# A change to a kernel

A Trainium2 kernel in Tile. Each change is traced through the code before it is run; then its result is given, and at the end why.

## The inputs

From the reference program:

~~~python
D_MODEL = 1024
BATCH = 1
SEQ = 128
DEPTH = 1
DEC_BATCH = 1
DEC_SEQ = 512
PAST_LEN = 256
GRID_W = 64
D_MIX = D_MODEL
D_RWKV = D_MIX // 2
HEAD_A = 64
N_HEADS_A = D_RWKV // HEAD_A
D_FNET = D_MIX // 4
N_FNET_GROUPS = 4
FNET_GW = D_FNET // N_FNET_GROUPS
D_POOL = D_MIX - D_RWKV - D_FNET
POOL_WINDOWS = (2, 4, 8, 16)
POOL_GW = D_POOL // len(POOL_WINDOWS)
DECAY_LORA = 64
AAA_LORA = 64
GATE_LORA = 128
N_DIR = 2
D_FF = 4 * D_MODEL
RMS_EPS = 1e-6
GN_EPS = 64e-5
R_OFF = 0
K_OFF = R_OFF + D_RWKV
V_OFF = K_OFF + D_RWKV
WD_OFF = V_OFF + D_RWKV
AD_OFF = WD_OFF + N_DIR * DECAY_LORA
GD_OFF = AD_OFF + N_DIR * AAA_LORA
SHIFT_END = GD_OFF + GATE_LORA
F_OFF = SHIFT_END
P_OFF = F_OFF + D_FNET
D_IN = P_OFF + D_POOL
kernel_name = "hybrid_rwkv7_fnet_pool_prefix_dit_step"
F32 = jnp.float32
_drawn_inputs = setup_inputs
def setup_inputs(seed: int = 0) -> dict:
    key = jax.random.key(seed)
    ks = jax.random.split(key, 32)
    nrm = lambda k, shape, s: jax.random.normal(k, shape, F32) * s
    D = D_MODEL
    return {
        "x_prompt": nrm(ks[0], (BATCH, SEQ, D), 1.0),
        "x_sample": nrm(ks[1], (DEC_BATCH, DEC_SEQ, D), 1.0),
        "state_wkv": nrm(ks[2], (DEC_BATCH, DEPTH, N_DIR, N_HEADS_A, HEAD_A, HEAD_A), 0.5),
        "c": nrm(ks[3], (DEC_BATCH, D), 1.0),
        "c_ctx": nrm(ks[4], (D,), 1.0),
        "w_ada": nrm(ks[5], (DEPTH, D, 6 * D), 0.5 * D ** -0.5),
        "b_ada": nrm(ks[6], (DEPTH, 6 * D), 0.02),
        "norm1_g": 1.0 + nrm(ks[7], (DEPTH, D), 0.05),
        "w_in": nrm(ks[8], (DEPTH, D, D_IN), D ** -0.5),
        "mu_shift": jax.random.uniform(ks[9], (DEPTH, SHIFT_END), F32),
        "w0": jax.random.uniform(ks[10], (DEPTH, N_DIR, D_RWKV), F32, -6.0, -1.0),
        "w_up": nrm(ks[11], (DEPTH, N_DIR, DECAY_LORA, D_RWKV), 0.1 * DECAY_LORA ** -0.5),
        "a0": nrm(ks[12], (DEPTH, N_DIR, D_RWKV), 0.1),
        "a_up": nrm(ks[13], (DEPTH, N_DIR, AAA_LORA, D_RWKV), 0.1 * AAA_LORA ** -0.5),
        "g_up": nrm(ks[14], (DEPTH, GATE_LORA, D_RWKV), GATE_LORA ** -0.5),
        "k_k": 0.85 + nrm(ks[15], (DEPTH, D_RWKV), 0.05),
        "k_a": 1.0 + nrm(ks[16], (DEPTH, D_RWKV), 0.05),
        "r_k": nrm(ks[17], (DEPTH, N_HEADS_A, HEAD_A), 0.1),
        "ln_x_w": 1.0 + nrm(ks[18], (DEPTH, D_RWKV), 0.05),
        "ln_x_b": nrm(ks[19], (DEPTH, D_RWKV), 0.02),
        "w_fnet": nrm(ks[20], (DEPTH, N_FNET_GROUPS, FNET_GW, FNET_GW), FNET_GW ** -0.5),
        "w_pool": nrm(ks[21], (DEPTH, len(POOL_WINDOWS), POOL_GW, POOL_GW), POOL_GW ** -0.5),
        "pool_scale": 1.0 + nrm(ks[22], (DEPTH, D_POOL), 0.05),
        "w_out": nrm(ks[23], (DEPTH, D_MIX, D), D_MIX ** -0.5),
        "norm2_g": 1.0 + nrm(ks[24], (DEPTH, D), 0.05),
        "w_ff1": nrm(ks[25], (DEPTH, D, D_FF), D ** -0.5),
        "w_ff2": nrm(ks[26], (DEPTH, D_FF, D), D_FF ** -0.5),
        "final_norm_g": 1.0 + nrm(ks[27], (D,), 0.05),
    }
def setup_inputs(seed=0):
    import zlib
    import numpy as np
    out = dict(_drawn_inputs(seed))
    spreads = {}
    factors = {'state_wkv': 6.341,
     'w_up': 6.604,
     'ln_x_w': 8.0,
     'ln_x_b': 48.388,
     'pool_scale': 8.0,
     'norm2_g': 4.065}
    for name, (base, spread) in spreads.items():
        noise = np.random.default_rng([zlib.crc32(name.encode()), seed]).standard_normal(out[name].shape)
        drawn = base * np.exp(spread * noise) if base else spread * noise
        out[name] = __import__('jax').numpy.asarray(drawn.astype(out[name].dtype))
    for name, factor in factors.items():
        out[name] = (out[name] * factor).astype(out[name].dtype)
    return out
~~~

## The kernel

This version passes the check below. Parts that the changes do not touch are left out, as marked.

~~~python
import math
from contextlib import ExitStack
import numpy as np
import concourse.bass as bass
import concourse.bacc as bacc
import concourse.tile as tile
from concourse import mybir
from concourse.bass_utils import run_bass_kernel_spmd
F32 = mybir.dt.float32
F32R = mybir.dt.float32r
BF16 = mybir.dt.bfloat16
AF = mybir.ActivationFunctionType
ALU = mybir.AluOpType
PSUM = bass.MemoryType.PSUM
P = 128
D = 1024
KB = 8
NP_ = 128
NS = 512
NT = NP_ + NS
HB = NT // 2
C = 64
NCH = NT // C
NJ = 4
DFF = 4096
K_OFF, V_OFF, WD_OFF, AD_OFF, GD_OFF, F_OFF, P_OFF = 512, 1024, 1536, 1664, 1792, 1920, 2176
DECAY = math.exp(-0.5)
F16 = mybir.dt.float16
HR = (slice(0, 64), slice(64, 128))
FB = 0.7
FC = 0.2
ADAR = 6
DN = 256
NA = 512
UG = 4
URG = 0.5
RB = 2
NW = 4
GDP = 3
BL = 3000.0
MR = 0.15
GAP = 50.0
DGAP = 100.0
EPS = 50.0
BP = 3000.0
BE = 0.0
GE = 100.0
LATS = {a + b: 60.0 if a == b else 100.0 for a in "PVSGAD" for b in "PVSGAD"}
SL = 0.5
WB = 3
NPAD = 1
FPO = 4
TA = 4
SR = 0.5
PR = 0.7
LA = 2
LT = 4
PW = 4
DB = 0.0
DC = 0.5
RS = 1024.0
ENGS = (mybir.EngineType.PE, mybir.EngineType.DVE, mybir.EngineType.Activation, mybir.EngineType.Pool)
LEVELS = (1, 2, 4, 8, 16, 32)
GROUPS = (((0, 1), (2, 3, 4, 5), (6, 7, 8, 9)), ((0, 1), (6, 7, 8, 9), (2, 3, 4, 5)))
PV = {}
# ... lines 66 to 70 left out
NPV = _n
def constants():
# ... lines 73 to 90 left out
    def dft(n, scale):
        a = 2 * np.pi * ((np.arange(n)[:, None] * np.arange(n)[None, :]) % n) / n
        return np.cos(a) * scale, np.sin(a) * scale
# ... lines 94 to 98 left out
    c["dft_c"] = np.tile(np.concatenate([c6, -s6], 1), (2, 1)).astype(f)
    def cnt(n, w):
        t = np.arange(n)
        return (np.clip(t + w - w // 2, 0, n) - np.clip(t - w // 2, 0, n)).astype(f)
    rc = []
# ... lines 104 to 108 left out
def bc(ap, n):
    a = ap.unsqueeze(1)
    return a.broadcast_to([ap.shape[0], n, ap.shape[1]])
class Clock:
    FIXED = dict(V=68.0, S=51.0, G=155.0, P=0.0)
    RATE = dict(V=1.04, S=0.83, G=2.1, P=0.0)
    DMA = 2200.0
    BW = 180.0
    BWL = 100.0
    def __init__(self):
        self.free = dict.fromkeys("PVSGD", 0.0)
        self.done, self.used, self.slots = {}, {}, {}
        self.end = 0.0
# ... lines 122 to 136 left out
        if e == "V" and name in ("tensor_scalar", "scalar_tensor_tensor") and a[0].space != PSUM and len(a) < 4:
            return 68.0 + 0.52 * n
        if e == "G" and name != "tensor_tensor":
            return 160.0 + 0.83 * n
        return self.FIXED[e] + self.RATE[e] * n
    def tile(self, x):
        t = x.tensor
        n = t.name
        if n not in self.done:
            self.done[n] = self.used[n] = 0.0, "P"
            m = getattr(t, "tag_meta", None)
            if m is not None:
                q = self.slots.setdefault(t.cap_key, [])
                q.append(n)
                b = t.bufs or m.bufs
                if len(q) > b:
                    self.done[n] = self.used[q[-1 - b]]
        return n
    def note(self, e, name, out, a, k):
        rd = [self.tile(x) for x in list(a) + list(k.values()) if hasattr(x, "tensor")]
        outs = [self.tile(x) for x in (out, k.get("accum_out")) if x is not None]
# ... lines 158 to 161 left out
        if e in "AD":
# ... lines 163 to 166 left out
            else:
                self.free["D"] = at + b / self.BW
        else:
            t = self.free[e] = at + self.cost(e, name, out, a, k)
        for n in outs:
# ... lines 172 to 174 left out
        if e != "A":
            self.end = max(self.end, t)
        return at, t
class Timed:
    def __init__(self, clock, key, eng):
        self.clock, self.key, self.eng = clock, key, eng
    def __getattr__(self, name):
        fn = getattr(self.eng, name)
        key = dict(S="A").get(self.key, "D") if name == "dma_start" else self.key
        def call(out, *a, **k):
            self.clock.note(key, name, out, a, k)
            return fn(out, *a, **k)
        return call
class Task:
    def __init__(self, gen, clock, ready=0.0, **kw):
        self.gen, self.clock, self.ready, self.state = gen, clock, ready, None
        self.__dict__.update(kw)
    def step(self):
        c = self.clock
        c.end = self.ready
        self.state = next(self.gen, "end")
        self.ready = c.end + 50.0
        if isinstance(self.state, (int, float)):
            self.ready += self.state
        elif hasattr(self.state, "tensor"):
            self.ready = c.done[self.state.tensor.name][0] + 50.0
        return self.state != "end"
def build(nc, tc, T):
    es = ExitStack()
    DRAM = bass.MemoryType.DRAM
    clock = Clock()
    V = Timed(clock, "V", nc.vector)
    S = Timed(clock, "S", nc.scalar)
    G = Timed(clock, "G", nc.gpsimd)
    PE = Timed(clock, "P", nc.tensor)
    dma = Timed(clock, "D", nc.sync).dma_start
    mm = PE.matmul
    def pin(start):
        prev = {}
        for i in nc.cur_bb.bb.instructions[start:]:
            if i.engine in ENGS:
                if i.engine in prev:
                    tc.add_manual_dep(i, prev[i.engine], mybir.DependencyInfo(mybir.DependencyClass.NoSync, mybir.DependencyReason.DATA),
                                      reason="program order")
                prev[i.engine] = i.name
    cp = es.enter_context(tc.tile_pool(name="cp", bufs=1))
    wp = es.enter_context(tc.tile_pool(name="wp", bufs=WB))
    dp = es.enter_context(tc.tile_pool(name="dp", bufs=1, space=DRAM))
    psb = es.enter_context(tc.tile_pool(name="psb", bufs=8, space=PSUM))
    def pm():
        return psb.tile([P, 512], F32, tag="b", name="pb")
    ident = cp.tile([P, P], F32, name="ident")
    dma(ident[:], T["ident"])
    ccr = wp.tile([P, 4, P], F32, tag="raw", name="ccr", bufs=RB)[0:16, 0, :]
    dma(ccr, T["cc"])
    prr = wp.tile([P, 4, P], F32, tag="raw", name="prr", bufs=RB)[0:NPV, 0, :]
    dma(prr, T["params"])
    w_in = T["w_in"].rearrange("(kb p) n -> p kb n", p=P)
# ... lines 233 to 235 left out
    def wsplit(src, c0, hf, lo_eng):
        r = wp.tile([P, 4, P], F32, tag="raw", name="raw", bufs=RB)
        dma(r[:], src[:, 4 * hf:4 * hf + 4, c0:c0 + P])
        hi = wp.tile([P, 4, P], F32R, tag="whi", name="whi")
        lo = wp.tile([P, 4, P], F32R, tag="wlo", name="wlo")
        S.copy(hi[:], r[:])
        lo_eng.tensor_tensor(lo[:], r[:], hi[:].bitcast(F32), op=ALU.subtract)
        return hi, lo
    def gemm_steps(pss, w, a, kb, first, last, extra=0):
        hi, lo = w
        ah, al = a
# ... lines 247 to 258 left out
    def gemm_kb(*args):
        for _ in gemm_steps(*args):
            pass
    def gemm(src, c0, a, lo_eng, halves=(0, 1), extra=0):
        pss = [pm(), pm()]
        for n, hf in enumerate(halves):
            w = wsplit(src, c0, hf, lo_eng)
            for i in range(4):
                gemm_kb(pss, w, a, 4 * hf + i, n == 0 and i == 0, n == len(halves) - 1 and i == 3, extra)
        return pss
    prm = cp.tile([P, NPV], F32, name="prm")
# ... lines 270 to 274 left out
    cc = cp.tile([P, 16], F32, name="ccol")
    V.tensor_copy(cc[:], ps0[:, 0:16])
    sgm = cp.tile([P, 16], F32, name="sgm")
    S.activation(sgm[:], cc[:], AF.Tanh, scale=0.5)
    V.tensor_scalar(sgm[:], sgm[:], 0.5, 0.5, op0=ALU.mult, op1=ALU.add)
    sil = cp.tile([P, KB, 32], F32, name="sil")
# ... lines 281 to 283 left out
    def pv(name, i=0, n=1):
        o = PV[name] + i
        return prm[:, o:o + n]
    half = cp.tile([P, 16], F32, name="halfm")
    V.memset(half[:], -0.5)
    mod = cp.tile([P, 48, 2], F32, name="mod")
    def ada_steps(k, pool, bufs, nk):
        for h in range(2):
            ps = pm()
            c0 = k * D + 512 * h
            for k2 in range(KB // nk):
                r = pool.tile([P, nk, 512], F32, tag="raw", name="raw", bufs=bufs)
                dma(r[:], T["w_ada"][nk * k2 * P:nk * (k2 + 1) * P, c0:c0 + 512].rearrange("(a p) n -> p a n", p=P))
                for i in range(nk):
                    kb = nk * k2 + i
                    q = 32 * (kb % 4)
                    for n in range(0, 512, NA):
                        mm(ps[q:q + 32, n:n + NA], sil[:, kb, :], r[:, i, n:n + NA], start=(kb < 4), stop=(kb >= 4), tile_position=(0, q))
                        yield
            asb = wp.tile([P, 512], F32, tag="raw", name="asb", bufs=RB)
            V.tensor_copy(asb[:], ps[:])
            yield
            ps2 = pm()
            for i in range(4):
                PE.transpose(ps2[:, i * P:(i + 1) * P], asb[:, i * P:(i + 1) * P], ident[:])
            yield
            ms = mod[:, 8 * k + 4 * h:8 * k + 4 * h + 4, :]
            V.tensor_reduce(ms, ps2[:].rearrange("p (n q c) -> p n c q", n=4, q=4)[:, :, 0:2, :], axis=mybir.AxisListType.X, op=ALU.add)
            V.tensor_tensor(ms, ms, pv("b_ada", 8 * k + 4 * h, 4).unsqueeze(2).broadcast_to([P, 4, 2]), op=ALU.add)
    def mcol(k, b, which):
        return mod[:, 8 * k + b, which:which + 1]
    gs1 = cp.tile([P, 8, 2], F32, name="gs1")
    gs2 = cp.tile([P, 8, 2], F32, name="gs2")
    def gscale(dst, k, gname):
        for i in range(2):
            V.scalar_tensor_tensor(dst[:, :, i], mod[:, 8 * k:8 * k + 8, i], 1.0, pv(gname, 0, 8), op0=ALU.add, op1=ALU.mult)
    SEG = ((0, slice(0, NP_)), (1, slice(NP_, NT)))
    HALF = [slice(h * HB, (h + 1) * HB) for h in range(2)]
    PCS = (slice(0, 512), slice(512, NT))
    mcs = ExitStack()
    mc = mcs.enter_context(tc.tile_pool(name="mc", bufs=1))
    def const(name, shape, dt=F32):
        return mc.tile(shape, dt, name=name)
# ... lines 327 to 332 left out
    hmu, omu = const("hmu", [P, 15]), const("omu", [P, 15])
    nkk_, hka, oka = const("nkkc", [P, 4]), const("hka", [P, 4]), const("oka", [P, 4])
    hw0 = const("hw0", [P, 16])
    XR = [[const(f"xr{d}{i}", [P, 2, C]) for i in range(3)] for d in range(2)]
    i2, ik, i16 = const("i2", [P, C]), const("ik", [P, C]), const("i16", [P, C], F16)
    th, adt, sg = const("th", [P, NT]), const("adt", [P, NT]), const("sg", [P, NT])
    acs = ExitStack()
    ap_ = acs.enter_context(tc.tile_pool(name="ap", bufs=1, side="right"))
    hh = ap_.tile([P, KB, NT], F32R, name="hhi")
    hl = ap_.tile([P, KB, NT], F32R, name="hlo")
    act1 = (hh, hl)
    pads = [ap_.tile([P, NT + 4], F32, name=f"pad{i}") for i in range(NPAD)]
    xin = [T["x_prompt"]] + [T["x_sample"][i * P:(i + 1) * P] for i in range(4)]
    with tc.tile_pool(name="xp", bufs=1) as xp:
        xt = []
        for t in range(5):
            x = xp.tile([P, D], F32, name=f"x{t}")
            dma(x[:], xin[t])
            xt.append(x)
        for k in (1, 0):
            for _ in ada_steps(k, xp, ADAR, 2):
                pass
        gscale(gs1, 1, "norm1_g")
        xT = xp.tile([P, KB, NT], F32, name="xT")
        for t in range(5):
            sq = xp.tile([P, D], F32, name="sq", bufs=2)
            st = xp.tile([P, 2], F32, name="st", bufs=3)
# ... lines 360 to 369 left out
        for kb in range(KB):
# ... lines 371 to 399 left out
    fpd = [dp.tile([P, NT], F32, name=f"fpd{i}") for i in range(4)]
    ycd = [dp.tile([P, NT], F32, name=f"ycd{i}") for i in range(8)]
    ukd = [[dp.tile([P, NT], F32, name=f"ukd{j}{i}") for i in range(3)] for j in range(NJ)]
    npad = [0]
    def evac(pss, pp):
        S.copy(pp[:, 1:1 + NP_], pss[0][:, 0:NP_])
        S.copy(pp[:, NP_ + 3:HB + 3], pss[0][:, NP_:HB])
        S.copy(pp[:, HB + 3:NT + 3], pss[1][:, 0:HB])
    def shift_a(mi, pp, q):
        G.tensor_tensor(q[:, 0:NP_], pp[:, 0:NP_], pp[:, 2:NP_ + 2], op=ALU.add)
        G.tensor_tensor(q[:, NP_:NT], pp[:, NP_ + 2:NT + 2], pp[:, NP_ + 4:NT + 4], op=ALU.add)
        G.tensor_scalar(q[:], q[:], hmu[:, mi:mi + 1], None, op0=ALU.mult)
    def shift_b(mi, pp, q, out):
        om = omu[:, mi:mi + 1]
        V.scalar_tensor_tensor(out[:, 0:NP_], pp[:, 1:1 + NP_], om, q[:, 0:NP_], op0=ALU.mult, op1=ALU.add)
        V.scalar_tensor_tensor(out[:, NP_:NT], pp[:, NP_ + 3:NT + 3], om, q[:, NP_:NT], op0=ALU.mult, op1=ALU.add)
    def proj(col, mi, out, q):
        pp = pads[npad[0] % len(pads)]
        npad[0] += 1
        evac(gemm(w_in, col, act1, V), pp)
        shift_a(mi, pp, q)
        shift_b(mi, pp, q, out)
    def mm2(lhsT, rhs):
        r = []
        for cs in PCS:
            ps = pm()
            w = cs.stop - cs.start
            mm(ps[:, 0:w], lhsT, rhs[:, cs], start=True, stop=True)
            r.append((cs, ps[:, 0:w]))
        return r
    def fnet(fp):
        dftc = fp.tile([P, P], F32, name="dftc")
        S.dma_start(dftc[:], T["dft_c"])
        dftp = fp.tile([P, 2 * P], F32, name="dftp")
        S.dma_start(dftp[:], T["dft_p"])
        wfn = fp.tile([P, 2, C], F32, name="wfn")
        S.dma_start(wfn[:], T["w_fnet"].rearrange("(b g) c d -> (g c) b d", g=2))
        cw = fp.tile([P, 2, 2, P], F32, name="cw")
        G.memset(cw[:], 0.0)
        yield
        for fb in range(2):
            ps = pm()
            for g in range(2):
                R = HR[g]
# ... lines 444 to 446 left out
            for g in range(2):
                R = HR[g]
                S.copy(cw[R, fb, :, g * C:(g + 1) * C], ps[R, 0:P].rearrange("p (a b) -> p a b", b=C))
        dss = []
        def load(t):
            dss.append(fp.tile([P, 2 * H1], F32, tag="ds", name="ds", bufs=2))
            S.dma_start(dss[-1][:], T["dft_s"][t * P:(t + 1) * P, :])
        H1 = NS // 2 + 1
        load(0)
        load(1)
        for fb in range(2):
            f = fp.tile([P, NT], F32, tag="f", name="f", bufs=2)
            S.dma_start(f[:], fpd[fb][:])
            yield
            gt = fp.tile([P, 5, 2, P], F32, tag="gt", name="gt")
            for t in range(5):
                ps = pm()
                mm(ps[:, 0:256], f[:, t * P:(t + 1) * P], cw[:, fb, :, :].rearrange("p a b -> p (a b)"), start=True, stop=True)
                yield
                S.copy(gt[:, t, :, :].rearrange("p a b -> p (a b)"), ps[:, 0:256])
            y = fp.tile([P, NT], F32, tag="yf", name="yf")
# ... lines 468 to 470 left out
            yield
            S.copy(y[:, 0:NP_], ps[:, 0:P])
            pss = [pm(), pm()]
            for t in range(4):
                ds_ = dss.pop(0)
                for s_ in range(2):
                    mm(pss[s_][:, 0:H1], gt[:, 1 + t, s_, :], ds_[:, s_ * H1:(s_ + 1) * H1], start=t == 0, stop=t == 3)
                    yield
                if t < 2 or fb == 0:
                    load((t + 2) % 4)
            sn = fp.tile([P, H1], F32, tag="sn", name="sn")
            S.copy(sn[:], pss[1][:, 0:H1])
# ... lines 483 to 487 left out
    def pool_mix(fp):
        wpl = fp.tile([P, 2, P], F32, name="wpl")
# ... lines 490 to 492 left out
        for pb in range(2):
            x = fp.tile([P, NT], F32, tag="px", name="px", bufs=2)
            S.dma_start(x[:], fpd[2 + pb][:])
            rc = fp.tile([P, NT], F32, tag="rc", name="rc", bufs=2)
            for g in range(2):
                S.dma_start(rc[64 * g:64 * g + 64, :], T["rcnt"][2 * pb + g:2 * pb + g + 1, :].broadcast_to([64, NT]))
            yield
            wmax = 4 ** (pb + 1)
            hw = wmax // 2
            x3 = x[:, NP_:NT].rearrange("p (a b) -> p a b", b=C)
            def doubling(shape, n, src, sl, tag):
                def new():
                    return fp.tile(shape, F32, tag=tag, name=tag, bufs=2)
# ... lines 506 to 521 left out
            dd = fp.tile([P, NT], F32, tag="dd", name="dd")
# ... lines 523 to 525 left out
            for g in range(2):
                R = HR[g]
# ... lines 528 to 537 left out
            yield
            S.dma_start(ycd[6 + pb][:], x[:])
    mp = mcs.enter_context(tc.tile_pool(name="mp", bufs=1))
    def tmp(tag, w=NT, bufs=1):
        return mp.tile([P, NT], F32, tag=tag, name=tag, bufs=bufs)[:, 0:w]
    def loras():
        proj(WD_OFF, 12, th, th)
        S.activation(th[:], th[:], AF.Tanh)
        for _ in begin(0):
            pass
        proj(AD_OFF, 13, adt, adt)
    KRV = ((K_OFF, 4), (0, 0), (V_OFF, 8))
    def krv(j):
        for i, (off, mi) in enumerate(KRV):
            u = ap_.tile([P, NT], F32, tag="shq", name="shq", bufs=2)
            proj(off + P * j, mi + j, u, u)
            dma(ukd[j][i][:], u[:])
    def rsq_bcast(sq, op0, s1, op1, s2):
        ps = pm()
        for t in range(5):
            mm(ps[:, 2 * t:2 * t + 2], sq[:, t * P:(t + 1) * P], hsel[:], start=True, stop=True)
            yield
        st = mp.tile([P, 20], F32, tag="st", name="st", bufs=2)
        V.tensor_scalar(st[:, 0:10], ps[:, 0:10], s1, s2, op0=op0, op1=op1)
        G.tensor_tensor(st[:, 10:20], st[:, 0:10], half[:, 0:10], op=ALU.pow)
        yield
        A = tmp("sq")
        V.tensor_copy(A.rearrange("p (a b) -> p a b", b=C), st[:, 10:20].unsqueeze(2).broadcast_to([P, 10, C]))
        yield
        r = []
        for cs in PCS:
            ps = pm()
            for t in range(cs.start // P, cs.stop // P):
                PE.transpose(ps[:, t * P - cs.start:(t + 1) * P - cs.start], A[:, t * P:(t + 1) * P], ident[:])
            r.append((cs, ps[:, 0:cs.stop - cs.start]))
        yield
        return r
    def begin(j):
        c = dict(j=j, ydone=set(), kdone=set())
        for i, n in enumerate("krv"):
            c[n] = mp.tile([P, NT], F32, tag="u" + n, name=n, bufs=2)
            S.dma_start(c[n][:], ukd[j][i][:])
        for d in range(2):
            s = mp.tile([P, C], F32, tag="s0", name="s0", bufs=4)
            S.dma_start(s[:], T["state"][d, P * j:P * j + P, :])
            c[d] = dict(s0=s)
        yield
        k, v = c["k"], c["v"]
        sq = tmp("sq")
        S.activation(sq, k[:], AF.Square, scale=pv("k_k", j))
        yield
        nkk = mp.tile([P, NT], F32, tag="nkk", name="nkk", bufs=2)
        rr = yield from rsq_bcast(sq, ALU.max, 1e-24, ALU.mult, 1.0)
        for cs, ps in rr:
            V.scalar_tensor_tensor(nkk[:, cs], k[:, cs], nkk_[:, j:j + 1], ps, op0=ALU.mult, op1=ALU.mult)
        c["nkk"] = nkk
        c["kds"] = mp.tile([P, NT], F32, tag="kds", name="kds", bufs=2)
        c["y"] = mp.tile([P, NT], F32, tag="y", name="y", bufs=2)
        vt = mp.tile([P, 5, 2, C], F32, tag="vt", name="vt", bufs=2)
        for p0, np_ in ((0, 3), (3, 2)):
            ps = pm()
            for a in range(np_):
                for i in range(2):
                    ch = 2 * (p0 + a) + 1 - i
                    mm(ps[HR[i], a * P:(a + 1) * P], v[:, ch * C:(ch + 1) * C], ident[:], start=True, stop=True)
            yield
            S.copy(vt[:, p0:p0 + np_].rearrange("p a h c -> p (a h c)"), ps[:, 0:np_ * P])
        c["vt"] = vt
        c["at"] = clock.end + 300.0
        ctx[j] = c
    def make_sets(pool, n, tag):
        r = []
        for i in range(n):
            o = pool.tile([P, 2, 2, 4 * C], F32, name=f"oop{tag}{i}", bufs=1)
            for q in range(2):
                V.memset(o[HR[1 - q], :, q, 0:C], 0.0)
                V.memset(o[HR[1 - q], :, q, 3 * C:4 * C], 0.0)
            bd = []
            for x in range(3):
                b = pool.tile([P, 4, P], F16, name=f"bd{tag}{i}{x}", bufs=1)
                G.memset(b[:], 0.0)
                bd.append(b)
            r.append((o, bd))
        return r
    nxr = [0, 0]
    ctx, slots, tokens = {}, [], []
    aux, preps, side, slow, gemms = queues = [[] for _ in range(5)]
    then = []
    def task(gen, ready=None, **kw):
        return Task(gen, clock, clock.end if ready is None else ready, **kw)
    def step(q):
        t = q[0]
        if not t.step():
            q.remove(t)
            if q and q is not gemms:
                q[0].ready = max(q[0].ready, t.ready)
    tail = [None]
    lm2 = lmask[:].rearrange("p a b c -> p (a b c)")
    def in_rest():
# ... lines 637 to 639 left out
        loads = [(b[2], hf) for b in blocks for hf in range(2)]
        def load():
            if loads:
                c0, hf = loads.pop(0)
                return wsplit(w_in, c0, hf, V)
        w = load()
        for j, i, off, mi in blocks:
# ... lines 647 to 660 left out
            u = sg if j == -1 else ap_.tile([P, NT], F32, tag="shq", name="shq", bufs=2)
# ... lines 662 to 664 left out
                def finish(i=i, u=u):
                    yield
                    S.dma_start(fpd[i][:], u[:])
            else:
                pp = pads[npad[0] % len(pads)]
                npad[0] += 1
                evac(pss, pp)
                def finish(j=j, i=i, mi=mi, pp=pp, u=u):
                    shift_a(mi, pp, u)
                    yield
                    shift_b(mi, pp, u, u)
                    yield
                    if j == -1:
                        S.activation(sg[:], sg[:], AF.Tanh, scale=0.5)
                        V.tensor_scalar(sg[:], sg[:], 0.5, 0.5, op0=ALU.mult, op1=ALU.add)
                        return
                    S.dma_start(ukd[j][i][:], u[:])
                    yield 3000
                    if i == 2:
                        ready.add(j)
            aux.append(task(finish()))
            yield
    ready = {0}
    def prep(c, d, g, pool, out):
        j, k, r, nkk = c["j"], c["k"], c["r"], c["nkk"]
# ... lines 690 to 694 left out
        c0 = chs[0]
        w = n * C
        cs = slice(c0 * C, c0 * C + w)
        def gtmp(tag, bufs=1):
            return mp.tile([P, 4 * C], F32, tag=tag, name=tag, bufs=bufs)[:, 0:w]
        def c3(ap):
            return ap.rearrange("p (a b) -> p a b", b=C)
        def s4(ap):
            return ap.rearrange("p (a t b) -> p a t b", t=2, b=C)
        ps = pm()
# ... lines 705 to 708 left out
        ps = pm()
# ... lines 710 to 713 left out
        L = gtmp("t1")
# ... lines 715 to 725 left out
        IP = gtmp("t0")
        S.activation(IP, L, AF.Exp, scale=-1.0)
# ... lines 728 to 731 left out
        pc = pool.tile([P, 4], F32, tag="pc", name="pc", bufs=8)
        AR = pool.tile([P, 2, 4, C], F32, tag="AR", name="AR")
        BK = pool.tile([P, 2, 4, C], F32, tag="BK", name="BK")
# ... lines 735 to 745 left out
        if c0 not in c["kdone"]:
# ... lines 747 to 752 left out
    def group(c, d, g, pool, own, pc, AR, BK):
# ... lines 754 to 758 left out
        c0 = chs[0]
        w = n * C
        cs = slice(c0 * C, c0 * C + w)
        def gtile(shape, tag, dt=F32, bufs=None):
            return pool.tile([P] + list(shape), dt, tag=tag, name=tag, **(dict(bufs=bufs) if bufs else {}))
        def s4(ap):
            return ap.rearrange("p (a t b) -> p a t b", t=2, b=C)
        def v4(ps, wd, m=n):
            return ps[:, 0:m * wd].rearrange("p (a b) -> p a b", b=wd)
        EB = gtile([2, 4, 3 * C], "EB")
# ... lines 769 to 775 left out
        U = n2 * 2
        for i in range(2):
            R = HR[i]
            V.tensor_tensor(NB[R, 0:U, i * C:(i + 1) * C].rearrange("p (a h) b -> p h a b", h=2), EB[R, :, i:n:2, 0:C],
                            i2[R].unsqueeze(1).unsqueeze(1).broadcast_to([64, 2, n2, C]), op=ALU.add)
        ps = pm()
# ... lines 782 to 785 left out
        AMV, XF = W1[:, 0], W1[:, 1]
        ps = pm()
# ... lines 788 to 791 left out
        def units():
            for u in range(U):
                for i in range(2):
                    yield u, i, HR[i]
        def diag(lhs, rhs, o=0):
            for u in range(U):
                mm(ps[:, (o + u) * C:(o + u + 1) * C], lhs[:, u, :], rhs(u), start=True, stop=True)
        X = gtile([4, C], "X", F16)
        XT, XN = XTa, XTb
        ps = pm()
# ... lines 802 to 806 left out
        ps = pm()
# ... lines 808 to 815 left out
        for li in range(1, len(LEVELS)):
# ... lines 817 to 826 left out
            if not last:
                X = gtile([4, C], "X", F16)
                XT, XN = XN, XT
# ... lines 830 to 837 left out
        XI = gtile([4, C], "XI", bufs=1)
        V.scalar_tensor_tensor(XI[:, 0:U, :], XF[:, 0, 0:U, :], -RS, bc(ik[:], U), op0=ALU.mult, op1=ALU.add)
        ps = pm()
# ... lines 841 to 846 left out
        ps = pm()
        for u, i, R in units():
            mm(ps[R, u * C:(u + 1) * C], R16[R, u, :], Y16[R, u, :], start=True, stop=True)
        YF = XF[:, 1]
        V.scalar_tensor_tensor(YF[:, 0:U, :], v4(ps, C, U), 1.0 / RS, YF[:, 0:U, :], op0=ALU.mult, op1=ALU.add)
        yield
        ps = pm()
# ... lines 854 to 859 left out
        OO = gtile([2, 4, P], "W1", bufs=NW)
# ... lines 861 to 871 left out
        def nextx():
            x = XR[d][nxr[d] % 3]
            nxr[d] += 1
            return x
# ... lines 876 to 911 left out
        if c0 not in c["ydone"]:
# ... lines 913 to 916 left out
    def post(c):
# ... lines 918 to 920 left out
        for cs, ps in pss:
# ... lines 922 to 929 left out
        for cs, ps in pss:
# ... lines 931 to 934 left out
        for cs, ps in pss:
            V.tensor_tensor(bo[:, cs], ps, c["v"][:, cs], op=ALU.mult)
        V.scalar_tensor_tensor(y[:], y[:], pv("ln_x_b", j), bo, op0=ALU.add, op1=ALU.add)
        pss = mm2(gup[:, P * j:P * j + P], sg)
        yield
        for cs, ps in pss:
            V.tensor_tensor(y[:, cs], ps, y[:, cs], op=ALU.mult)
        yield
        S.dma_start(ycd[j][:], y[:])
    def run_groups(todo):
        todo, left, active, prepared, begun = list(todo), {}, [], [], {0}
        chained = [0.0, 0.0]
# ... lines 947 to 953 left out
        def one_prep(j, g, d):
            tok = tokens.pop(0)
            out = []
            yield from prep(ctx[j], d, g, tok, out)
            prepared.append((j, g, d, tok, out[0], clock.end))
        def gemm_step():
            t = clock.free["P"]
            step(gemms)
            spent[0] += clock.free["P"] - t
        while todo or active or prepared or preps:
# ... lines 964 to 1027 left out
            if a.state == "end":
                active.remove(a)
                left[a.j] -= 1
                if left[a.j] == 0:
                    def close(j=a.j):
                        yield from post(ctx[j])
                        done.add(j)
                    side.append(task(close()))
        while any(queues):
            for q in queues:
                if q:
                    step(q)
    done = set()
    krv(0)
    loras()
    def open_slots(pool, n, tag, ptok, ntok):
        slots.extend((pool, x) for x in make_sets(pool, n, tag))
        tokens.extend([ptok] * ntok)
    pA = mcs.enter_context(tc.tile_pool(name="pA", bufs=3))
    open_slots(pA, 3, "a", mcs.enter_context(tc.tile_pool(name="qA", bufs=TA)), TA)
    def side_pool(name, fn):
        with tc.tile_pool(name=name, bufs=1, side="right") as fp:
            yield from fn(fp)
    def gated(out, ps, h, k, b, in1):
        if h == 0:
            V.scalar_tensor_tensor(out[:, 0:NP_], ps[:, 0:NP_], mcol(k, b, 0), in1[:, 0:NP_], op0=ALU.mult, op1=ALU.add)
            V.scalar_tensor_tensor(out[:, NP_:HB], ps[:, NP_:HB], mcol(k, b, 1), in1[:, NP_:HB], op0=ALU.mult, op1=ALU.add)
        else:
            V.scalar_tensor_tensor(out[:, HB:NT], ps[:, 0:HB], mcol(k, b, 1), in1[:, HB:NT], op0=ALU.mult, op1=ALU.add)
    def out_half():
        w = wsplit(w_out, 0, 1, V)
        for b in range(KB):
            pss = [pm(), pm()]
            for k4 in range(4):
                if k4 == 1 and b + 1 < KB:
                    w2 = wsplit(w_out, (b + 1) * P, 1, V)
                for _ in gemm_steps(pss, w, (late["mh"], late["ml"]), k4, k4 == 0, k4 == 3):
                    yield w[1]
                yield w[1]
            w = w2
            for h in range(2):
                gated(late["x1"][:, b, :], pss[h], h, 2, b, late["x1"][:, b, :])
    late = {}
    es2 = ExitStack()
    def prepare_out():
        rx = es2.enter_context(tc.tile_pool(name="rx", bufs=1, side="right"))
        ra = mcs.enter_context(tc.tile_pool(name="ra", bufs=1, side="right"))
        x1 = late["x1"] = rx.tile([P, KB, NT], F32, name="x1")
        mh = late["mh"] = ra.tile([P, 4, NT], F32R, name="mh")
        ml = late["ml"] = ra.tile([P, 4, NT], F32R, name="ml")
        for kb in range(4):
            yc = ra.tile([P, NT], F32, tag="xq", name="yc", bufs=2)
            S.dma_start(yc[:], ycd[4 + kb][:])
            yield
            S.copy(mh[:, kb, :], yc[:])
            yield
            V.tensor_tensor(ml[:, kb, :], yc[:], mh[:, kb, :].bitcast(F32), op=ALU.subtract)
        for t in range(5):
            x = ra.tile([P, D], F32, tag="xq", name="xq", bufs=2)
            S.dma_start(x[:], xin[t])
            yield
            for q in range(2):
                ps = pm()
                for i in range(4):
                    PE.transpose(ps[:, i * P:(i + 1) * P], x[:, (4 * q + i) * P:(4 * q + i + 1) * P], ident[:])
                yield
                S.copy(x1[:, 4 * q:4 * q + 4, t * P:(t + 1) * P], ps[:].rearrange("p (a b) -> p a b", a=4))
        gemms.append(task(out_half()))
    def second():
        acs.close()
        gemms.extend(task(ada_steps(k, wp, RB, 1)) for k in (2, 4, 3, 5))
        def more():
            yield from side_pool("fp", fnet)
            yield from side_pool("fp2", pool_mix)
            yield from prepare_out()
        slow.append(task(more()))
    start = len(nc.cur_bb.bb.instructions)
    gemms.append(task(in_rest()))
# ... lines 1106 to 1112 left out
    with tc.tile_pool(name="fc", bufs=1) as fc:
        h2h = fc.tile([P, KB, NT + 2], F32R, name="h2h")
        h2l = fc.tile([P, KB, NT + 2], F32R, name="h2l")
        rs = fc.tile([P, NT], F32, name="rs")
        ones = fc.tile([P, 1], F32, name="ones")
# ... lines 1118 to 1121 left out
        with tc.tile_pool(name="mo", bufs=1) as mo:
            mh = mo.tile([P, 4, NT], F32R, name="mh2")
            ml = mo.tile([P, 4, NT], F32R, name="ml2")
            for kb in range(4):
                yc = mo.tile([P, NT], F32, tag="yc", name="yc2", bufs=4)
# ... lines 1127 to 1129 left out
            ssq = mo.tile([P, NT], F32, name="ssq")
            for b in range(KB):
# ... lines 1132 to 1140 left out
                else:
                    sq = mo.tile([P, NT], F32, tag="sq", name="sq", bufs=2)
# ... lines 1143 to 1147 left out
            st = mo.tile([P, 10], F32, name="st2")
            V.tensor_scalar(st[:, 0:5], ps[:, 0:5], 1.0 / D, 1e-6, op0=ALU.mult, op1=ALU.add)
            G.tensor_tensor(st[:, 5:10], st[:, 0:5], half[:, 0:5], op=ALU.pow)
            A = mo.tile([P, 5, P], F32, name="rsb")
# ... lines 1152 to 1157 left out
        with tc.tile_pool(name="ffp", bufs=1) as ffp:
            for q in range(4):
                fh = ffp.tile([P, KB, NT], F32R, tag="fh", name="fh")
                fl = ffp.tile([P, KB, NT], F32R, tag="fl", name="fl")
                for b in range(KB):
                    pss = gemm(w_ff1, (q * KB + b) * P, (h2h, h2l), G, extra=2)
                    sb = ffp.tile([P, 2], F32, tag="sb", name="sb", bufs=3)
                    V.tensor_copy(sb[:], pss[1][:, HB:HB + 2])
                    t = ffp.tile([P, NT], F32, tag="rl", name="rl", bufs=2)
# ... lines 1167 to 1177 left out
        with tc.tile_pool(name="op", bufs=2) as op:
            gf = op.tile([P, D], F32, name="gf", bufs=1)
            dma(gf[:], T["final_g"].broadcast_to([P, D]))
            outs = [T["y_prompt"]] + [T["y_sample"][i * P:(i + 1) * P] for i in range(4)]
            for t in range(5):
                pss = []
                st = op.tile([P, 4], F32, name="st3", bufs=3)
                for q in range(2):
# ... lines 1186 to 1188 left out
                    junk = op.tile([P, 512], F32, tag="junk", name="junk")
# ... lines 1190 to 1194 left out
                o = op.tile([P, D], F32, tag="o", name="o")
# ... lines 1196 to 1218 left out
OUTS = {"y_prompt": (NP_, D), "y_sample": (NS, D), "out_state": (2, 512, C)}
def kernel(**inputs):
    arrays = layout(inputs)
    nc = bacc.Bacc("TRN2", target_bir_lowering=False, num_devices=1)
    T = {}
    for k, v in arrays.items():
        T[k] = nc.dram_tensor(k, v.shape, mybir.dt.from_np(v.dtype), kind="ExternalInput").ap()
    for k, s in OUTS.items():
        T[k] = nc.dram_tensor(k, s, F32, kind="ExternalOutput").ap()
# ... lines 1228 to 1233 left out
~~~

## The check

Each version is built for the chip and then run in the instruction-level simulator with its race detector on. The run must end, and the outputs must be finite and agree with the reference within bounds. A version can fail by a data race, a semaphore race, a deadlock, NaN or inf, wrong values, a read of memory that it has not written, or a refusal by the build. The simulator fills memory that was never written with NaN and refuses most reads of bytes that still belong to an earlier tile. Tile gives a tile its slot at its first write; tiles of one tag take their slots in the order in which the code first writes them, while other ready work may be reordered; a deadlock over slots is found when the kernel is built. The race detector takes semaphore waits and drains, with what follows from them, as order. Queue order serves between TensorE's matmuls and transposes, except in the row-tile case below; on another engine it does not order a compute instruction's write after an earlier compute instruction's read, whatever the distance. It also counts as data races, when nothing orders them, two engines on one PSUM bank and 32-partition quadrant, reads included; two matmuls from different row tiles of one tiling mode into one bank and quadrant; and two Pool instructions in which different Q7 cores both read or both write the same 16 partitions, the cores being counted from each operand's start partition. A wait on an engine's compute instruction covers its earlier compute instructions. Most reads of SBUF or PSUM bytes last written under another tensor's name are refused, padding included.

## Change 1, to the kernel above

~~~diff
--- before.py
+++ after.py
@@ -31,25 +31,25 @@
 FC = 0.2
 ADAR = 6
 DN = 256
-NA = 512
-UG = 4
+AH = 3
+UG = 5
 URG = 0.5
 RB = 2
-NW = 4
-GDP = 3
-BL = 3000.0
+NW = 3
+GDP = 4
+BL = 4000.0
 MR = 0.15
 GAP = 50.0
 DGAP = 100.0
-EPS = 50.0
-BP = 3000.0
+EPS = 80.0
+BP = 6000.0
 BE = 0.0
 GE = 100.0
 LATS = {a + b: 60.0 if a == b else 100.0 for a in "PVSGAD" for b in "PVSGAD"}
 SL = 0.5
 WB = 3
 NPAD = 1
-FPO = 4
+FPO = 3
 TA = 4
 SR = 0.5
 PR = 0.7
@@ -172,7 +172,7 @@
             self.done[n] = t, e
         for n in rd + outs:
             self.used[n] = max(self.used[n], (t, e))
-        if e != "A":
+        if e not in "AD":
             self.end = max(self.end, t)
         return at, t
 class Timed:
@@ -287,29 +287,40 @@
     half = cp.tile([P, 16], F32, name="halfm")
     V.memset(half[:], -0.5)
     mod = cp.tile([P, 48, 2], F32, name="mod")
-    def ada_steps(k, pool, bufs, nk):
-        for h in range(2):
-            ps = pm()
-            c0 = k * D + 512 * h
-            for k2 in range(KB // nk):
-                r = pool.tile([P, nk, 512], F32, tag="raw", name="raw", bufs=bufs)
-                dma(r[:], T["w_ada"][nk * k2 * P:nk * (k2 + 1) * P, c0:c0 + 512].rearrange("(a p) n -> p a n", p=P))
-                for i in range(nk):
-                    kb = nk * k2 + i
-                    q = 32 * (kb % 4)
-                    for n in range(0, 512, NA):
-                        mm(ps[q:q + 32, n:n + NA], sil[:, kb, :], r[:, i, n:n + NA], start=(kb < 4), stop=(kb >= 4), tile_position=(0, q))
-                        yield
+    def ada_steps(ks, slots, nk, ahead):
+        todo = [(k, h, k2) for k in ks for h in range(2) for k2 in range(KB // nk)]
+        place = {}
+        def load(n):
+            if n < len(todo):
+                k, h, k2 = todo[n]
+                pool, tag, bufs = slots[n % len(slots)]
+                place[n] = pool.tile([P, nk, 512], F32, tag=tag, name="wa", bufs=bufs)
+                c0 = k * D + 512 * h
+                dma(place[n][:], T["w_ada"][nk * k2 * P:nk * (k2 + 1) * P, c0:c0 + 512].rearrange("(a p) n -> p a n", p=P))
+        for n in range(ahead):
+            load(n)
+        for n, (k, h, k2) in enumerate(todo):
+            load(n + ahead)
+            r = place.pop(n)
+            yield r[:]
+            if k2 == 0:
+                ps = pm()
+            for i in range(nk):
+                kb = nk * k2 + i
+                q = 32 * (kb % 4)
+                mm(ps[q:q + 32, :], sil[:, kb, :], r[:, i, :], start=(kb < 4), stop=(kb >= 4), tile_position=(0, q))
+            if k2 < KB // nk - 1:
+                continue
             asb = wp.tile([P, 512], F32, tag="raw", name="asb", bufs=RB)
             V.tensor_copy(asb[:], ps[:])
             yield
             ps2 = pm()
             for i in range(4):
                 PE.transpose(ps2[:, i * P:(i + 1) * P], asb[:, i * P:(i + 1) * P], ident[:])
-            yield
             ms = mod[:, 8 * k + 4 * h:8 * k + 4 * h + 4, :]
             V.tensor_reduce(ms, ps2[:].rearrange("p (n q c) -> p n c q", n=4, q=4)[:, :, 0:2, :], axis=mybir.AxisListType.X, op=ALU.add)
             V.tensor_tensor(ms, ms, pv("b_ada", 8 * k + 4 * h, 4).unsqueeze(2).broadcast_to([P, 4, 2]), op=ALU.add)
+            yield
     def mcol(k, b, which):
         return mod[:, 8 * k + b, which:which + 1]
     gs1 = cp.tile([P, 8, 2], F32, name="gs1")
@@ -349,9 +360,8 @@
             x = xp.tile([P, D], F32, name=f"x{t}")
             dma(x[:], xin[t])
             xt.append(x)
-        for k in (1, 0):
-            for _ in ada_steps(k, xp, ADAR, 2):
-                pass
+        for _ in ada_steps((1, 0), [(xp, "raw", ADAR)], 2, 0):
+            pass
         gscale(gs1, 1, "norm1_g")
         xT = xp.tile([P, KB, NT], F32, name="xT")
         for t in range(5):
@@ -405,20 +415,21 @@
         S.copy(pp[:, 1:1 + NP_], pss[0][:, 0:NP_])
         S.copy(pp[:, NP_ + 3:HB + 3], pss[0][:, NP_:HB])
         S.copy(pp[:, HB + 3:NT + 3], pss[1][:, 0:HB])
-    def shift_a(mi, pp, q):
-        G.tensor_tensor(q[:, 0:NP_], pp[:, 0:NP_], pp[:, 2:NP_ + 2], op=ALU.add)
-        G.tensor_tensor(q[:, NP_:NT], pp[:, NP_ + 2:NT + 2], pp[:, NP_ + 4:NT + 4], op=ALU.add)
-        G.tensor_scalar(q[:], q[:], hmu[:, mi:mi + 1], None, op0=ALU.mult)
+    def shift_a(mi, pp, q, eng):
+        eng.tensor_tensor(q[:, 0:NP_], pp[:, 0:NP_], pp[:, 2:NP_ + 2], op=ALU.add)
+        eng.tensor_tensor(q[:, NP_:NT], pp[:, NP_ + 2:NT + 2], pp[:, NP_ + 4:NT + 4], op=ALU.add)
+        V.tensor_scalar(q[:], q[:], hmu[:, mi:mi + 1], None, op0=ALU.mult)
     def shift_b(mi, pp, q, out):
         om = omu[:, mi:mi + 1]
         V.scalar_tensor_tensor(out[:, 0:NP_], pp[:, 1:1 + NP_], om, q[:, 0:NP_], op0=ALU.mult, op1=ALU.add)
         V.scalar_tensor_tensor(out[:, NP_:NT], pp[:, NP_ + 3:NT + 3], om, q[:, NP_:NT], op0=ALU.mult, op1=ALU.add)
-    def proj(col, mi, out, q):
-        pp = pads[npad[0] % len(pads)]
-        npad[0] += 1
-        evac(gemm(w_in, col, act1, V), pp)
-        shift_a(mi, pp, q)
-        shift_b(mi, pp, q, out)
+    def proj(pool, col, mi, out):
+        pp = pool.tile([P, NT + 4], F32, tag="pp", name="pp", bufs=3)
+        for z in (0, NP_ + 1, NP_ + 2, NT + 3):
+            G.memset(pp[:, z:z + 1], 0.0)
+        evac(gemm(w_in, col, act1, G), pp)
+        shift_a(mi, pp, out, V)
+        shift_b(mi, pp, out, out)
     def mm2(lhsT, rhs):
         r = []
         for cs in PCS:
@@ -436,7 +447,7 @@
         S.dma_start(wfn[:], T["w_fnet"].rearrange("(b g) c d -> (g c) b d", g=2))
         cw = fp.tile([P, 2, 2, P], F32, name="cw")
         G.memset(cw[:], 0.0)
-        yield
+        yield wfn[:]
         for fb in range(2):
             ps = pm()
             for g in range(2):
@@ -457,7 +468,7 @@
         for fb in range(2):
             f = fp.tile([P, NT], F32, tag="f", name="f", bufs=2)
             S.dma_start(f[:], fpd[fb][:])
-            yield
+            yield f[:]
             gt = fp.tile([P, 5, 2, P], F32, tag="gt", name="gt")
             for t in range(5):
                 ps = pm()
@@ -473,6 +484,7 @@
             pss = [pm(), pm()]
             for t in range(4):
                 ds_ = dss.pop(0)
+                yield ds_[:]
                 for s_ in range(2):
                     mm(pss[s_][:, 0:H1], gt[:, 1 + t, s_, :], ds_[:, s_ * H1:(s_ + 1) * H1], start=t == 0, stop=t == 3)
                     yield
@@ -490,13 +502,17 @@
         G.memset(wpl[:], 0.0)
         for g in range(2):
             S.dma_start(wpl[64 * g:64 * g + 64, :, 64 * g:64 * g + 64], T["w_pool"].rearrange("(b g) c d -> g c b d", g=2)[g])
+        xs = []
         for pb in range(2):
-            x = fp.tile([P, NT], F32, tag="px", name="px", bufs=2)
+            x = fp.tile([P, NT], F32, name=f"px{pb}")
             S.dma_start(x[:], fpd[2 + pb][:])
-            rc = fp.tile([P, NT], F32, tag="rc", name="rc", bufs=2)
+            rc = fp.tile([P, NT], F32, name=f"rc{pb}")
             for g in range(2):
                 S.dma_start(rc[64 * g:64 * g + 64, :], T["rcnt"][2 * pb + g:2 * pb + g + 1, :].broadcast_to([64, NT]))
-            yield
+            xs.append((x, rc))
+        for pb in range(2):
+            x, rc = xs.pop(0)
+            yield rc[:]
             wmax = 4 ** (pb + 1)
             hw = wmax // 2
             x3 = x[:, NP_:NT].rearrange("p (a b) -> p a b", b=C)
@@ -540,18 +556,7 @@
     mp = mcs.enter_context(tc.tile_pool(name="mp", bufs=1))
     def tmp(tag, w=NT, bufs=1):
         return mp.tile([P, NT], F32, tag=tag, name=tag, bufs=bufs)[:, 0:w]
-    def loras():
-        proj(WD_OFF, 12, th, th)
-        S.activation(th[:], th[:], AF.Tanh)
-        for _ in begin(0):
-            pass
-        proj(AD_OFF, 13, adt, adt)
     KRV = ((K_OFF, 4), (0, 0), (V_OFF, 8))
-    def krv(j):
-        for i, (off, mi) in enumerate(KRV):
-            u = ap_.tile([P, NT], F32, tag="shq", name="shq", bufs=2)
-            proj(off + P * j, mi + j, u, u)
-            dma(ukd[j][i][:], u[:])
     def rsq_bcast(sq, op0, s1, op1, s2):
         ps = pm()
         for t in range(5):
@@ -572,16 +577,33 @@
             r.append((cs, ps[:, 0:cs.stop - cs.start]))
         yield
         return r
-    def begin(j):
-        c = dict(j=j, ydone=set(), kdone=set())
-        for i, n in enumerate("krv"):
+    def first():
+        with tc.tile_pool(name="pq", bufs=1) as pq:
+            c = {n: mp.tile([P, NT], F32, tag="u" + n, name=n, bufs=2) for n in "krv"}
+            proj(pq, K_OFF, 4, c["k"])
+            proj(pq, WD_OFF, 12, th)
+            S.activation(th[:], th[:], AF.Tanh)
+            b = begin(0, c)
+            while "nkk" not in c:
+                next(b)
+            proj(pq, AD_OFF, 13, adt)
+            proj(pq, 0, 0, c["r"])
+            proj(pq, V_OFF, 8, c["v"])
+            for _ in b:
+                pass
+    def begin(j, c=None):
+        given = c is not None
+        c = c if given else {}
+        c.update(j=j, ydone=set(), kdone=set())
+        for i, n in enumerate("krv" if not given else ""):
             c[n] = mp.tile([P, NT], F32, tag="u" + n, name=n, bufs=2)
             S.dma_start(c[n][:], ukd[j][i][:])
         for d in range(2):
             s = mp.tile([P, C], F32, tag="s0", name="s0", bufs=4)
             S.dma_start(s[:], T["state"][d, P * j:P * j + P, :])
             c[d] = dict(s0=s)
-        yield
+        if not given:
+            yield c["k"][:]
         k, v = c["k"], c["v"]
         sq = tmp("sq")
         S.activation(sq, k[:], AF.Square, scale=pv("k_k", j))
@@ -591,6 +613,7 @@
         for cs, ps in rr:
             V.scalar_tensor_tensor(nkk[:, cs], k[:, cs], nkk_[:, j:j + 1], ps, op0=ALU.mult, op1=ALU.mult)
         c["nkk"] = nkk
+        yield
         c["kds"] = mp.tile([P, NT], F32, tag="kds", name="kds", bufs=2)
         c["y"] = mp.tile([P, NT], F32, tag="y", name="y", bufs=2)
         vt = mp.tile([P, 5, 2, C], F32, tag="vt", name="vt", bufs=2)
@@ -623,6 +646,7 @@
     ctx, slots, tokens = {}, [], []
     aux, preps, side, slow, gemms = queues = [[] for _ in range(5)]
     then = []
+    late = {}
     def task(gen, ready=None, **kw):
         return Task(gen, clock, clock.end if ready is None else ready, **kw)
     def step(q):
@@ -670,13 +694,14 @@
                 npad[0] += 1
                 evac(pss, pp)
                 def finish(j=j, i=i, mi=mi, pp=pp, u=u):
-                    shift_a(mi, pp, u)
+                    shift_a(mi, pp, u, G)
                     yield
                     shift_b(mi, pp, u, u)
                     yield
                     if j == -1:
                         S.activation(sg[:], sg[:], AF.Tanh, scale=0.5)
                         V.tensor_scalar(sg[:], sg[:], 0.5, 0.5, op0=ALU.mult, op1=ALU.add)
+                        late["sg"] = True
                         return
                     S.dma_start(ukd[j][i][:], u[:])
                     yield 3000
@@ -935,6 +960,8 @@
         for cs, ps in pss:
             V.tensor_tensor(bo[:, cs], ps, c["v"][:, cs], op=ALU.mult)
         V.scalar_tensor_tensor(y[:], y[:], pv("ln_x_b", j), bo, op0=ALU.add, op1=ALU.add)
+        while "sg" not in late:
+            yield
         pss = mm2(gup[:, P * j:P * j + P], sg)
         yield
         for cs, ps in pss:
@@ -1038,8 +1065,7 @@
                 if q:
                     step(q)
     done = set()
-    krv(0)
-    loras()
+    first()
     def open_slots(pool, n, tag, ptok, ntok):
         slots.extend((pool, x) for x in make_sets(pool, n, tag))
         tokens.extend([ptok] * ntok)
@@ -1067,7 +1093,6 @@
             w = w2
             for h in range(2):
                 gated(late["x1"][:, b, :], pss[h], h, 2, b, late["x1"][:, b, :])
-    late = {}
     es2 = ExitStack()
     def prepare_out():
         rx = es2.enter_context(tc.tile_pool(name="rx", bufs=1, side="right"))
@@ -1075,27 +1100,37 @@
         x1 = late["x1"] = rx.tile([P, KB, NT], F32, name="x1")
         mh = late["mh"] = ra.tile([P, 4, NT], F32R, name="mh")
         ml = late["ml"] = ra.tile([P, 4, NT], F32R, name="ml")
+        loads = [ycd[4 + kb][:] for kb in range(4)] + [x for x in xin]
+        place = []
+        def load():
+            if loads:
+                src = loads.pop(0)
+                place.append(ra.tile([P, D], F32, tag="xq", name="xq", bufs=2))
+                S.dma_start(place[-1][:, 0:src.shape[1]], src)
+        load()
+        load()
         for kb in range(4):
-            yc = ra.tile([P, NT], F32, tag="xq", name="yc", bufs=2)
-            S.dma_start(yc[:], ycd[4 + kb][:])
-            yield
-            S.copy(mh[:, kb, :], yc[:])
-            yield
-            V.tensor_tensor(ml[:, kb, :], yc[:], mh[:, kb, :].bitcast(F32), op=ALU.subtract)
+            yc = place.pop(0)[:, 0:NT]
+            yield yc
+            S.copy(mh[:, kb, :], yc)
+            yield
+            V.tensor_tensor(ml[:, kb, :], yc, mh[:, kb, :].bitcast(F32), op=ALU.subtract)
+            yield
+            load()
         for t in range(5):
-            x = ra.tile([P, D], F32, tag="xq", name="xq", bufs=2)
-            S.dma_start(x[:], xin[t])
-            yield
+            x = place.pop(0)
+            yield x[:]
             for q in range(2):
                 ps = pm()
                 for i in range(4):
                     PE.transpose(ps[:, i * P:(i + 1) * P], x[:, (4 * q + i) * P:(4 * q + i + 1) * P], ident[:])
                 yield
                 S.copy(x1[:, 4 * q:4 * q + 4, t * P:(t + 1) * P], ps[:].rearrange("p (a b) -> p a b", a=4))
+            load()
         gemms.append(task(out_half()))
     def second():
         acs.close()
-        gemms.extend(task(ada_steps(k, wp, RB, 1)) for k in (2, 4, 3, 5))
+        gemms.append(task(ada_steps((2, 4, 3, 5), [(wp, "whi", WB), (wp, "wlo", WB)], 1, AH)))
         def more():
             yield from side_pool("fp", fnet)
             yield from side_pool("fp2", pool_mix)
~~~

### Trace

1. Hunks in order.
- Constants: `NA` removed, `AH = 3` added; `UG`, `NW` (4 to 3, `bufs` of tag "W1"), `GDP`, `BL`, `EPS`, `BP`, `FPO` retuned.
- `Clock.note`: DMAs no longer advance `end`; emission order changes.
- `ada_steps`: one generator over several `k`, prefetch `ahead`, tiles from a list of (pool, tag, bufs); PSUM tag "b"; `asb` in `wp` "raw".
- First call: `xp` "raw", 6 slots, `nk=2`, `ahead=0`.
- `shift_a` takes an engine; `proj` takes a new `pp` from a pool with four memsets; `gemm` low part on G.
- `fnet`, `pool_mix`: yields return APs; `px`, `rc` become four named tiles.
- `loras`, `krv` removed; `first()` opens pool "pq"; `begin` accepts `c`.
- `late` moved up; `late["sg"]` gates `post`.
- `prepare_out`: tag "xq" prefetched two deep.
- `second`: late ada uses tags "whi"/"wlo" of `wp`, `ahead=3`.

2. Ada accumulation. `ps = pm()` at `k2 == 0`; kb 0..3 write quadrants 0, 32, 64, 96 with `start=True`, kb 4..7 add onto the same quadrants. The Trainium skill, "PSUM — Partial Sum Buffer", states that a first matmul clears bits only on the quadrants it writes, so the four groups are independent. Output width 512 fp32 is one bank. All are column tiles `(0, q)` of one row tile. In the first call n runs 0..15 with load(n) just before use, and 6 slots cover one live tile.

3. Late ada slots. 4×2×8 = 64 entries. Even n take "whi", odd n "wlo", 3 slots each. A tile is [128,1,512] fp32, 2048 bytes, equal to [128,4,128] F32R, so the tag size is unchanged. Prologue loads 0, 1, 2; trip 0 loads 3, giving whi {0,2}, wlo {1,3}. Trip 5 loads 8 with 5, 6, 7 live: again two per tag. Trips 61..63 load nothing (`if n < len(todo)`). Load 6 reuses the slot of tile 0, whose matmul was emitted at trip 0. Each tile is DMA-written as plain F32 and read as F32. Does `out_half` compete for these tags? It is appended behind ada in `gemms` and `step` advances `q[0]`; its first `wsplit` runs only when stepped. The scheduler body is left out.

4. PSUM holding across yields. `ps` stays live over 7 yields, where the old per-matmul yields were 8, but each now waits on a DMA in the clock model; other tasks keep taking tiles of tag "b" (8 slots). `ps2` is now written and reduced with no yield between. A slot cycle would need eight held banks whose release lies behind a blocked instruction in pinned order; how many groups are active is set in `run_groups`, left out.

5. `proj` pads. `evac` writes columns 1..128, 131..322 and 323..642 of 644. The memsets cover 0, 129, 130, 643. `shift_a` reads 0..127, 2..129, 130..641 and 132..643: every column is written under the name `pp`. GpSimd memset into SBUF is legal. The V instructions read `pp` and `out` from partition 0. `shift_a` writes `out` fully before `tensor_scalar` reads it, then `shift_b` updates it in place with identical ranges. Five `pp` tiles rotate through 3 slots, each released after its `shift_b`.

6. `lo_eng = G` in `proj`: `tensor_tensor(lo[:], r[:], hi[:].bitcast(F32))`, all SBUF and full 128 partitions, so each core keeps its own 16 partitions. The F32R output on Pool is the form already built by `gemm(w_ff1, ..., G)`. The shared `pads` tile is still used by `in_rest`; its zero columns are written in left-out lines, which the diff does not touch.

7. `first()` order. k is projected, then `th`, then `begin(0, c)` runs until `c["nkk"] = nkk`, after which the new `yield` stops it. Up to there it reads only `k`; `v = c["v"]` is a binding. `proj(pq, V_OFF, 8, c["v"])` precedes `for _ in b`, which emits the matmuls reading `v`. `mi` values 4, 0, 8 match `KRV` at j=0. The PSUM tiles `rr` are consumed before the yield. `ukd[0]` is now unwritten, and its printed reader is skipped by `"krv" if not given else ""`; `begun = {0}` marks head pair 0 as started. `ctx` and `tmp` exist before `first()` is called.

8. Space. "pq" adds 3 × 2576 bytes, about 7.6 KiB with padding, and closes before `pA` and `qA` open, where the footprint is larger. `mp` tags are first requested while "pq" is open; whether a pool's extent is fixed at close or grows is builder behaviour and carries no verdict here. `px0/1`, `rc0/1` are four tiles of 2560 bytes, equal to two tags of two. "xq" stays 2 × 4096. `NW = 3` shrinks "W1".

9. `prepare_out`. Nine loads: 0..3 from `ycd[4..7]` into columns 0:640, 4..8 full rows of x. Reads use `[:, 0:NT]` for the first four, so columns 640..1023 are never read. Trip kb=0 reads tile 0, then `load()` issues load 2 into its slot, after both readers are emitted. Trip kb=3 issues load 5; t=0 reads tile 4, issues 6; t=2 issues 8; t=4 reads 8. The early load of `ycd[5]` follows `fnet` and `pool_mix`, which `more()` finishes first, so the DRAM writes are traced earlier.

10. AP yields. `Task.step` looks up `c.done[...tensor.name]`; `wfn`, `f`, `ds_`, `rc`, `r`, `yc`, `x`, `c["k"]` each had a `dma_start` through `Timed`, so the key exists. In `fnet` the new yield holds two unwritten `pss` tiles, which take slots only at first write.

11. `sg`. With the new timing, `post` could be traced before the sigmoid; `while "sg" not in late: yield` holds `mm2(gup..., sg)` until `late["sg"] = True`, set after the last write. `late` is defined before both users. The final drain loop steps `aux` as well as `side`, so the spin ends. In `finish`, V's `tensor_scalar` now follows G's adds on `u`; Tile tracks that dependency.

12. `NW = 3`, `GDP`, `UG`, `FPO`. `OO = gtile(..., "W1", bufs=NW)` shares a tag with `W1`. How many are live per pool with three sets open depends on left-out lines of `group` and `run_groups`; a build deadlock cannot be shown or excluded from printed lines.

13. Weighing. No printed line yields a certain fault. Possible ones, ranked: a slot deadlock from `NW = 3` or held PSUM banks (steps 4, 12), then a space refusal around "pq" (step 8). The riskiest new access is the read of `pp`'s border columns in a rotating slot, closed by `G.memset(pp[:, z:z + 1], 0.0)` for z in 0, 129, 130, 643. The version is expected to pass.

Verdict before the run: it passes the check (chance of passing: 66 in 100).

### Result

The version passed the check.

## Why change 1 passed

A near version read memory that it had not written, or went out of bounds:

~~~text
RuntimeError: Attempt to read data for sbuf tensor v_444 (id: 84) accessed memory that's potentially conflicting with
  - x2_134 (line 360, 
~~~

From that version to this one:

~~~diff
--- before.py
+++ after.py
@@ -33,15 +33,15 @@
 DN = 256
 AH = 3
-UG = 4
+UG = 5
 URG = 0.5
 RB = 2
 NW = 3
-GDP = 3
-BL = 3000.0
+GDP = 4
+BL = 4000.0
 MR = 0.15
 GAP = 50.0
 DGAP = 100.0
-EPS = 50.0
-BP = 5000.0
+EPS = 80.0
+BP = 6000.0
 BE = 0.0
 GE = 100.0
@@ -614,4 +614,5 @@
             V.scalar_tensor_tensor(nkk[:, cs], k[:, cs], nkk_[:, j:j + 1], ps, op0=ALU.mult, op1=ALU.mult)
         c["nkk"] = nkk
+        yield
         c["kds"] = mp.tile([P, NT], F32, tag="kds", name="kds", bufs=2)
         c["y"] = mp.tile([P, NT], F32, tag="y", name="y", bufs=2)
@@ -646,4 +647,5 @@
     aux, preps, side, slow, gemms = queues = [[] for _ in range(5)]
     then = []
+    late = {}
     def task(gen, ready=None, **kw):
         return Task(gen, clock, clock.end if ready is None else ready, **kw)
@@ -700,4 +702,5 @@
                         S.activation(sg[:], sg[:], AF.Tanh, scale=0.5)
                         V.tensor_scalar(sg[:], sg[:], 0.5, 0.5, op0=ALU.mult, op1=ALU.add)
+                        late["sg"] = True
                         return
                     S.dma_start(ukd[j][i][:], u[:])
@@ -958,4 +961,6 @@
             V.tensor_tensor(bo[:, cs], ps, c["v"][:, cs], op=ALU.mult)
         V.scalar_tensor_tensor(y[:], y[:], pv("ln_x_b", j), bo, op0=ALU.add, op1=ALU.add)
+        while "sg" not in late:
+            yield
         pss = mm2(gup[:, P * j:P * j + P], sg)
         yield
@@ -1089,5 +1094,4 @@
             for h in range(2):
                 gated(late["x1"][:, b, :], pss[h], h, 2, b, late["x1"][:, b, :])
-    late = {}
     es2 = ExitStack()
     def prepare_out():
~~~

The easiest place to break was the order of emission in `first()`. It drives the generator with `while "nkk" not in c: next(b)` and only afterwards runs `proj(pq, V_OFF, 8, c["v"])`, the first write of `v` for head pair 0. The rule comes from the code: `next(b)` runs to the next `yield`, not to the point where the loop condition turns false.

In the near version no `yield` followed `c["nkk"] = nkk`. The `next(b)` call that set the key therefore went on and emitted the six matmuls `mm(ps[HR[i], a * P:(a + 1) * P], v[:, ch * C:(ch + 1) * C], ident[:], start=True, stop=True)` of the first block, (0, 3), before the V projection was traced. Tile records dependencies in trace order, so these reads had no writer to wait for. The message fits: a read of `v_444` met bytes of `x2_134`, an input tile of the closed pool "xp". It does not name the reading instruction; these matmuls are the only printed reads of a `v` tile traced before its first write.

The added `yield` stops the generator there, and `for _ in b` emits the reads after the projection. On a chip the near version would likely build `vt` from stale bytes (not run).

The trace in hindsight. Step 7 decided it: the new `yield` after `c["nkk"] = nkk` holds the matmuls on `v` behind the V projection. Step 13 ranked the `pp` borders as riskiest; the near version shows it was `v`.

The last sentence of step 10 holds only at t = 0: at t = 1, 2 and 3 the new `yield ds_[:]` in `fnet` holds two `pss` tiles that the matmuls of t = 0 have already written.

Steps 3, 4, 6 and 12 rested on left-out lines, step 8 on builder behaviour. The result settles those doubts for this build: no slot deadlock with `NW = 3`, no space refusal around "pq".

To carry over. Where a change steps a generator until a key appears and writes one of the generator's inputs afterwards, follow the last `next()` to the `yield` it really stops at. Every tile read on the way there must already have its write emitted.
